# A change to a kernel

A Trainium2 kernel in raw Bass. Each change is traced through the code before it is run; then its result is given, and at the end why.

## The inputs

From the reference program:

~~~python
D_MODEL = 1024
BATCH = 1
SEQ = 2048
DEPTH = 1
CTX_LEN = 256
GRID_W = 64
MIX_W = D_MODEL
HEAD_DIM = 64
ATT_W = MIX_W // 2
HYENA_W = MIX_W - ATT_W
N_HEADS = ATT_W // HEAD_DIM
N_KV_HEADS = 2
GQA_GROUP = N_HEADS // N_KV_HEADS
KV_W = N_KV_HEADS * HEAD_DIM
ATT_SCALE = HEAD_DIM ** -0.5
WINDOW = 128
Q_BLOCK = 128
NEG_INF = -1e30
ROPE_THETA = 10000.0
ROPE_PAIRS = HEAD_DIM // 4
HYENA_ORDER = 2
HYENA_PROJ_W = (HYENA_ORDER + 1) * HYENA_W
HYENA_BANDS = 16
HYENA_EMB = 2 * HYENA_BANDS + 1
HYENA_FILTER_HIDDEN = 64
SHORT_CONV = 3
DECAY_TARGET = 1e-2
FAST_DECAY_PCT = 0.3
SLOW_DECAY_PCT = 1.5
K_OFF = ATT_W
V_OFF = ATT_W + KV_W
HY_OFF = ATT_W + 2 * KV_W
PROJ_W = HY_OFF + HYENA_PROJ_W
N_GROUPS = 4
EXPERTS_PER_GROUP = 8
N_EXPERTS = N_GROUPS * EXPERTS_PER_GROUP
EXPERT_HIDDEN = D_MODEL // 2
TOP_K = 2
MOE_BLOCK = 128
EPS = 1e-6
kernel_name = 'hymba_swa_hyena_hmoe_dit_block'
~~~

The reference program's inputs, by name, type and shape:

~~~text
x: float32 [1, 2048, 1024]
c: float32 [1, 1024]
ctx: float32 [1, 256, 1024]
c_ctx: float32 [1024]
ada_w: float32 [1, 1024, 6144]
ada_b: float32 [1, 6144]
norm1_w: float32 [1, 1024]
w_in: float32 [1, 1024, 2304]
q_norm_w: float32 [1, 64]
k_norm_w: float32 [1, 64]
attn_sink: float32 [1, 8]
hy_conv_w: float32 [1, 3, 1536]
hy_conv_b: float32 [1, 1536]
hy_w1: float32 [1, 33, 64]
hy_b1: float32 [1, 64]
hy_w2: float32 [1, 64, 64]
hy_b2: float32 [1, 64]
hy_w3: float32 [1, 64, 2048]
hy_sin_freq: float32 [1, 2, 64]
hy_skip: float32 [1, 2, 512]
group_norm_w: float32 [1, 1024]
w_out: float32 [1, 1024, 1024]
norm2_w: float32 [1, 1024]
router_g_w: float32 [1, 1024, 4]
router_g_b: float32 [1, 4]
router_e_w: float32 [1, 1024, 32]
router_e_b: float32 [1, 32]
exp_w1: float32 [1, 32, 1024, 512]
exp_w3: float32 [1, 32, 1024, 512]
exp_w2: float32 [1, 32, 512, 1024]
~~~

## The kernel

This version passes the check below. Parts that the changes do not touch are left out, as marked.

~~~python
from contextlib import ExitStack, contextmanager
import numpy as np
import concourse.bass as bass
from concourse import mybir
F32 = mybir.dt.float32
F32R = mybir.dt.float32r
I32 = mybir.dt.int32
U32 = mybir.dt.uint32
ALU = mybir.AluOpType
ACT = mybir.ActivationFunctionType
AX = mybir.AxisListType
P = 128
D = 1024
T = 2048
C = 256
KT = D // P
NT = T // P
# ... lines 18 to 21 left out
Q = 16
NE = 32
NG, EPG = 4, 8
FH = 512
# ... lines 26 to 28 left out
LANE = 128
NL = HW // LANE
NOWHERE = 4095
CAP = T
LOT = 32
# ... lines 34 to 132 left out
class Env:
    def __init__(self, nc, stack, inputs, debug=False):
        self.nc, self.stack, self.i, self.debug = nc, stack, inputs, debug
        self.sems = {}
    def sem(self, name):
        assert name not in self.sems
        self.sems[name] = self.nc.alloc_semaphore(name=name)
        return self.sems[name]
    def stage(self, clear):
        @contextmanager
        def scope():
            with ExitStack() as st:
                yield st
            if clear:
                self.nc.clear_and_free_semaphores(list(self.sems.values()))
                self.nc.all_engine_barrier(sem_only=True)
                self.sems = {}
        return scope()
    def sb(self, stack, name, shape, dt=F32):
        return stack.enter_context(self.nc.sbuf_tensor("sb_" + name, shape, dt))
    def ps(self, stack, name, shape, dt=F32):
        return stack.enter_context(self.nc.psum_tensor("ps_" + name, shape, dt))
# ... lines 155 to 157 left out
class Chain:
    def __init__(self, eng, sem):
        self.eng, self.sem, self.n = eng, sem, 0
# ... lines 161 to 164 left out
    def wait(self, n=None):
        self.eng.wait_ge(self.sem, self.n if n is None else n)
PW = 256
def stage12(e, g):
# ... lines 169 to 173 left out
    CHUNKS = T // 512
# ... lines 175 to 177 left out
    EX, EA = 8, 6
# ... lines 179 to 182 left out
    with e.stage(clear=False) as st:
# ... lines 184 to 249 left out
        scaled = e.sem("s1_rows_scaled")
# ... lines 251 to 287 left out
        block = st.enter_context(nc.Block(no_gpsimd_drain=True))
# ... lines 289 to 293 left out
        def _(sp):
# ... lines 295 to 300 left out
            def load_x(t):
                if t >= 2:
                    sp.wait_ge(scaled, t - 1)
# ... lines 304 to 358 left out
        def _(pe):
# ... lines 360 to 377 left out
            def turn(t):
                pe.wait_ge(scaled, t + 1)
                if t == 0:
                    pe.wait_ge(cols_ok, 2)
                else:
                    pe.wait_ge(x_a, t)
                    if t > EX:
                        pe.wait_ge(x_v, t - EX)
                for k in range(KT):
                    ins = pe.transpose(tp[:, k, :], xn[:, t % 2, k * P:(k + 1) * P], g.ident[:, :])
                ins.then_inc(x_t, 1)
# ... lines 389 to 456 left out
        def _(act):
# ... lines 458 to 485 left out
            def scale(t):
# ... lines 487 to 489 left out
                act.activation(xn[:, t % 2, :], xr[:, t % 2, :], ACT.Identity, scale=rs[:, t % 2, :]).then_inc(scaled, 1)
            def turned_copy(t):
                dst, at = x_tile(t)
                act.wait_ge(x_t, t + 1)
                first = 4 if t >= EX else 0
                act.copy(dst[:, first:KT, at:at + P], tp[:, first:KT, :]).then_inc(x_a, 1)
# ... lines 496 to 527 left out
            for s in range(N + 2):
# ... lines 529 to 551 left out
                if s == 30:
                    act.wait_ge(ld_win, 16)
                    act.wait_ge(scaled, NX)
# ... lines 555 to 564 left out
        def _(ve):
# ... lines 566 to 575 left out
            for first in range(0, 2 * CHUNKS, 2):
                pair, layer = (first, first + 1), first // CHUNKS
# ... lines 578 to 614 left out
            def scale(t):
# ... lines 616 to 618 left out
                ve.tensor_scalar(xn[:, t % 2, :], xr[:, t % 2, :], rs[:, t % 2, :], None, ALU.mult).then_inc(scaled, 1)
# ... lines 620 to 674 left out
        def _(pool):
# ... lines 676 to 686 left out
            def root(t):
                pool.wait_ge(summed, t + 1)
                if t >= 2:
                    pool.wait_ge(scaled, t - 1)
                pool.tensor_scalar(ss[:, t % 2, :], ss[:, t % 2, :], 1.0 / D, EPS, ALU.mult, ALU.add).then_inc(pol, 1)
# ... lines 692 to 700 left out
def stage3(e, g):
# ... lines 702 to 704 left out
    CH = T // 512
# ... lines 706 to 719 left out
    with e.stage(clear=False) as st:
# ... lines 721 to 730 left out
        table = g.fwd[:, :, :, :].rearrange("p q r k -> p (q r k)")
# ... lines 732 to 761 left out
        e.sems["last_spectra_stored"] = g.last_spectra
        block = st.enter_context(nc.Block(no_gpsimd_drain=True))
# ... lines 764 to 772 left out
        def _(sp):
# ... lines 774 to 810 left out
        def _(pe):
# ... lines 812 to 814 left out
            def product(job):
# ... lines 816 to 826 left out
                else:
                    _, high, low, _ = rows(n + 1)
# ... lines 829 to 835 left out
            def turn_values(job):
                kind, _, n = job
# ... lines 838 to 854 left out
            def turn(ct):
                pe.wait_ge(conv, ct + 1)
                for b in range(4):
                    if ct >= 1:
                        pe.wait_ge(z_cp, 4 * ct + b - 3)
                    for a in range(4):
                        ins = pe.transpose(ap[:, b, a * P:(a + 1) * P], y[:, 4 * b + a::Q], g.ident[:, :])
                    ins.then_inc(h_tr, 1)
# ... lines 863 to 879 left out
        def _(act):
            def weights_high(n):
                act.wait_ge(ldw[n % 2], 16 * ((n + 1) // 2))
                act.copy(wh[:, n % 2, :, :], w[:, n % 2, :, :]).then_inc(w_hi, 1)
            def modulate(n):
                x, _, _, a = rows(n)
# ... lines 886 to 889 left out
            def rows_high(n):
                x, high, _, _ = rows(n)
# ... lines 892 to 895 left out
            def weigh(n):
                kind, _, _ = qk[n]
# ... lines 898 to 957 left out
        def _(ve):
            ch = Chain(ve, dve)
            ve.memset(eps[:, :], EPS).then_inc(zeroed, 1)
            def modulate(n):
                x, _, _, a = rows(n)
# ... lines 963 to 966 left out
            def rows_low(n):
                x, high, low, _ = rows(n)
                ve.wait_ge(h_hi, n)
                ve.tensor_tensor(low, x, high.bitcast(F32), ALU.subtract).then_inc(lo, 1)
            def weights_low(n):
                ve.wait_ge(w_hi, n)
                ve.tensor_tensor(wl[:, n % 2, :, :], w[:, n % 2, :, :], wh[:, n % 2, :, :].bitcast(F32), ALU.subtract).then_inc(w_lo, 1)
            def rotate(n):
                kind, _, c = qk[n]
# ... lines 976 to 1031 left out
            for n in range(CH):
                first, last = max(n * 512 - 1, 0), T if n == CH - 1 else n * 512 + 511
# ... lines 1034 to 1044 left out
        def _(pool):
# ... lines 1046 to 1060 left out
def stage4(e, g):
# ... lines 1062 to 1080 left out
    with e.stage(clear=True) as st:
# ... lines 1082 to 1090 left out
        sp_ = e.sb(st, "sp", [P, 4, 32, 32])
# ... lines 1092 to 1113 left out
        e.sems["hyena_last_tile_stored"] = g.last_hyena_tile
        dve = e.sem("s4_dve")
        block = st.enter_context(nc.Block(no_gpsimd_drain=True))
# ... lines 1117 to 1122 left out
        def evacuated(eng, s, j, n):
            u = use_of[s, j, n]
            eng.wait_ge(r_act if uses[u] == "a" else r_dve, nth[u])
        @block.sync
        def _(sp):
# ... lines 1128 to 1183 left out
            sp.dma_start(g.wo[:, 0:KT // 2, :], i["w_out"][0, 0:D // 2].rearrange("(k p) n -> p k n", p=P)).then_inc(ld_att, 16)
# ... lines 1185 to 1190 left out
        def _(pe):
# ... lines 1192 to 1196 left out
            def first(j, n):
                l, o = jobs[j]
                if o == 0 and n == 0 and l >= 1:
                    pe.wait_ge(ld_z[l % 3], 16)
                if o == 1 and n % 2 == 0:
                    pe.wait_ge(z_ok, 4 * (j - 2) + n // 2 + 1)
                b = bank("I", j, n)
                for a in range(2):
                    ins = pe.matmul(rg[:, b, 256 * a:256 * a + 256], zr[l % 3][:, 2 * n + a, :],
                                    fwd[:, 2 * n + a, :, :].rearrange("p r k -> p (r k)"), start=True, stop=True)
                ins.then_inc(r_mm, 1)
# ... lines 1208 to 1336 left out
        def _(act):
# ... lines 1338 to 1343 left out
            def first(j, n):
                u = use_of["I", j, n]
                act.wait_ge(r_mm, u + 1)
                act.copy(sp_[:, :, 4 * n:4 * n + 4, :].rearrange("p s m g -> p m s g"),
                         rg[:, u % NB, :].rearrange("p (m s g) -> p m s g", m=4, s=4)).then_inc(r_act, 1)
# ... lines 1349 to 1387 left out
        def _(ve):
# ... lines 1389 to 1435 left out
        def _(pool):
# ... lines 1437 to 1451 left out
        self.half, self.par = half + off // 2, off % 2
# ... lines 1453 to 1455 left out
def wait(eng, sem, value):
    if not (isinstance(value, int) and value <= 0):
        eng.wait_ge(sem, value)
# ... lines 1459 to 1461 left out
def stage5(e, g):
    nc, i = e.nc, e.i
    KEYS = C + 3 * P
    with e.stage(clear=False) as st:
# ... lines 1466 to 1496 left out
        xr = [e.sb(st, f"xres{b}", [P, D]) for b in range(2)]
        x2 = [e.sb(st, f"x2_{b}", [P, D]) for b in range(2)]
        xn = [e.sb(st, f"xn2_{b}", [P, D]) for b in range(2)]
        h2T = e.sb(st, "h2T", [P, KT, P])
        lg = e.sb(st, "lg", [P, 2, NG + NE])
# ... lines 1502 to 1504 left out
        powers = e.sb(st, "powers", [P, 3])
        selg = e.sb(st, "selg", [P, NG, EPG])
        pick = e.sb(st, "pick", [P, 2, 3, NE])
        pos = e.sb(st, "pos", [P, 2, NE])
        pxs = e.sb(st, "pxs", [P, 2, NE])
# ... lines 1510 to 1515 stand in the diff
        M = e.ps(st, "M", [P, 2, 512])
        R = M[:, 1, 0:P]
# ... lines 1518 to 1525 left out
        e.sems["hyena_last_rows_gated_stored"] = g.last_gated
# ... lines 1527 to 1537 left out
        ex = e.sem("s5_exponentials")
# ... lines 1539 to 1542 left out
        pv = e.sem("s5_values_product")
# ... lines 1544 to 1567 left out
        sc = [e.sem(f"s5_records_scattered{b}") for b in range(2)]
        st_x = [e.sem(f"s5_rows_stored{b}") for b in range(2)]
        dve = e.sem("s5_dve")
        ps = e.sem("s5_pool")
        ld_h = [e.sem(f"s5_hyena_rows_loaded{b}") for b in range(2)]
        n2d = e.sem("s5_residual_variance_inverted")
        counted = e.sem("s5_rows_counted")
# ... lines 1575 to 1580 stand in the diff
        later = [
                  (upper[:, :], i["upper"]), (rank8[:, :], i["rank8"]), (slot0[:, :], i["slot0"]),
                  (token[:, :], i["token"]),
# ... lines 1584 to 1587 left out
                  (g1[:, :], g.gate_dram[0:D].partition_broadcast(P))]
        order = [4 * (p % 2) + p // 2 for p in range(NH)]
        turns = [(0, 1), (2,), (3,), (4,), (5, 6), (7,), (8,), (9,)]
        @block.sync
# ... lines 1592 to 1597 stand in the diff
                    row, quarters = gate_rows(g)
                    sp.dma_start(row, g.gate_dram[D:2 * D].partition_broadcast(P)).then_inc(ld_lead, 16)
                    for q in range(4):
                        sp.dma_start(quarters[q * (P // 4):(q + 1) * (P // 4), :],
                                     g.gate_dram[D + q * (D // 4):D + (q + 1) * (D // 4)].partition_broadcast(P // 4)).then_inc(ld_lead, 16)
# ... lines 1603 to 1610 left out
                if scores:
                    b = t.back(-1)
                    if b.n == 0:
                        sp.dma_start(wo[:, KT // 2:, :], i["w_out"][0, D // 2:].rearrange("(k p) n -> p k n", p=P)).then_inc(ld_wo, 16)
                        sp.wait_ge(g.last_gated, 16)
                if values:
                    wait(sp, res, t.n - 1)
                    sp.dma_start(xr[t.par][:, :], i["x"][0, bass.ds(t.n * P, P), :]).then_inc(ld_x[t.par], 16)
# ... lines 1619 to 1621 left out
                if route:
                    b = t.back(2)
                    sp.wait_ge(res, b.n + 1)
                    sp.dma_start(e.out[0, bass.ds(b.n * P, P), :], x2[b.par][:, :]).then_inc(st_x[b.par], 16)
                    sp.wait_ge(xnd, b.n + 1)
                    sp.dma_start(g.xn_dram[bass.ds(b.n * P, P), :], xn[b.par][:, :]).then_inc(st_x[b.par], 16)
                if t.n == 0:
                    queries()
                if scores:
                    b = t.back(-1)
                    wait(sp, t1, b.n - 1)
                    sp.dma_start(mix[b.par][:, 1, :], g.hyo_dram[bass.ds(b.n * P, P), :]).then_inc(ld_h[b.par], 16)
# ... lines 1634 to 1640 left out
            for b in range(2):
                sp.wait_ge(st_x[b], 32 * (NT // 2))
            sp.wait_ge(ld_lead, 16 * 10)
        @block.gpsimd
        def _(pool):
            carry = g.carry
            pool.memset(fill, NOWHERE).then_inc(setup, 1)
            pool.memset(carry[:, :], 0.0).then_inc(setup, 1)
# ... lines 1649 to 1651 left out
            pool.dma_start(g.table.rearrange("(p a) c -> p (a c)", p=P), fill).then_inc(filled, 16)
            pool.wait_ge(filled, 16)
            def do(ins):
                ins.then_inc(ps, 1)
                pool.wait_ge(ps, 1)
                pool.sem_clear(ps)
            def rsqrt(y, v, n):
                return pool.tensor_tensor(y, v, powers[:, 1:1 + n], ALU.pow)
            def step(t, scores, values, project, route, place):
                pl = t.back(3)
                b = pl.par
                def picks():
                    wait(pool, sc[b], 32 * pl.half)
# ... lines 1665 to 1667 left out
                    pool.wait_ge(rt1, pl.n + 1)
# ... lines 1669 to 1686 left out
                if place:
                    def weights():
                        pool.wait_ge(gex, pl.n + 1)
# ... lines 1690 to 1693 left out
                        do(pool.tensor_tensor(rec[:, b, 1, 1:2].bitcast(F32), rec[:, b, 0, 1:2].bitcast(F32), r4[:, b, 5:6],
                                              ALU.mult))
                    if pl.n == NT - 1:
                        pool.wait_ge(pxr, pl.n + 1)
                        pool.sem_inc(passed_p, 1)
                        do(pool.tensor_tensor(carry[:, :], pxs[:, 1, :], carry[:, :], ALU.add))
# ... lines 1700 to 1704 left out
                    else:
                        weights()
                        pool.wait_ge(pxr, pl.n + 1)
# ... lines 1708 to 1713 stand in the diff
                        do(pool.tensor_tensor(pos[:, :, :], pick[:, b, 0:2, :],
                                              pxs[:, 0:1, :].broadcast_to([P, 2, NE]), ALU.mult))
                        n = NE
# ... lines 1717 to 1719 left out
                        pool.tensor_copy(idx[:, b, :], pos[:, :, 0:1].rearrange("p a b -> p (a b)")).then_inc(rec_ok, 1)
                        pool.wait_ge(rec_ok, pl.n + 1)
                        pool.sem_inc(passed_p, 1)
                    for k in range(2):
                        pool.indirect_dma_start(g.table[0:NE * CAP, :],
# ... lines 1725 to 1730 stand in the diff
                    do(pool.tensor_scalar(nw[:, 1, :], ms[:, t.par, :], 1.0 / HW, EPS, ALU.mult, ALU.add))
                    rsqrt(nw[:, 0, :], nw[:, 1, :], 2).then_inc(mxr, 1)
            pipeline(pool, step)
            for b in range(2):
                pool.wait_ge(sc[b], 32 * (NT // 2 - b))
        @block.tensor
        def _(pe):
            pe.wait_ge(setup, 6)
            def step(t, scores, values, project, route, place):
                nx, pj, ro, pl = t.back(-1), t.back(1), t.back(2), t.back(3)
# ... lines 1741 to 1776 left out
                def tile_values(half, chunks=range(5)):
# ... lines 1778 to 1787 left out
                    if a == 4:
                        ins.then_inc(pv, 1)
# ... lines 1790 to 1803 left out
                def prefix():
                    pe.wait_ge(picked, pl.n + 1)
# ... lines 1806 to 1826 left out
                if t.n == NT:
# ... lines 1828 to 1834 left out
                    pe.wait_ge(pxr, pl.n + 1)
# ... lines 1836 to 1838 left out
                if t.n > NT:
# ... lines 1840 to 1842 left out
                    if route:
                        pe.wait_ge(pxr, pl.n + 1)
# ... lines 1845 to 1853 left out
                if place:
                    pe.wait_ge(pxr, pl.n + 1)
# ... lines 1856 to 1888 left out
        def _(act):
            def step(t, scores, values, project, route, place):
                nx, pj, ro, pl = t.back(-1), t.back(1), t.back(2), t.back(3)
# ... lines 1892 to 1908 left out
                def weights_high(k):
                    if k == KT // 2:
                        act.wait_ge(ld_wo, 16)
                    act.activation(woh[:, k, :], wo[:, k, :], ACT.Identity, scale=g.cols[:, C_GN + k:C_GN + k + 1])\
                       .then_inc(wo_hi, 1)
# ... lines 1914 to 1919 left out
                def square_rows():
                    act.wait_ge(res, ro.n + 1)
                    wait(act, sqa, min(ro.n + 2, NT) if isinstance(ro.n, int) else ro.n + 2)
                    wait(act, xnd, ro.n)
                    act.activation(xn[ro.par][:, :], x2[ro.par][:, :], ACT.Square, accum_out=n2[:, 3:4]).then_inc(sq2, 1)
                def weigh_groups():
                    act.wait_ge(picked, pl.n + 1)
                    act.activation(gexp[:, pl.par, :], lg[:, pl.par, 0:NG], ACT.Exp, bias=r4[:, pl.par, 0:1],
                                   accum_out=r4[:, pl.par, 4:5])
                    act.activation(r4[:, pl.par, 5:6], r4[:, pl.par, 3:4], ACT.Exp).then_inc(gex, 1)
# ... lines 1930 to 1970 left out
                if values:
                    act.wait_ge(pv, 2 * t.n + 2)
# ... lines 1973 to 1989 left out
        def _(ve):
# ... lines 1991 to 1993 left out
            def do(ins):
                ins.then_inc(dve, 1)
                ve.wait_ge(dve, 1)
                ve.sem_clear(dve)
            def step(t, scores, values, project, route, place):
                nx, pj, ro, pl = t.back(-1), t.back(1), t.back(2), t.back(3)
# ... lines 2000 to 2051 left out
                def read_prefix():
                    ve.wait_ge(px, pl.n + 1)
                    wait(ve, rec_ok, pl.n)
                    if pl.n == NT - 1:
                        ve.wait_ge(based, 1)
                        ve.sem_inc(passed, 1)
                        ve.tensor_copy(pxs[:, 1, :], Rt[:, 96:96 + NE]).then_inc(pxr, 1)
# ... lines 2059 to 2061 left out
                        ve.tensor_copy(idx[:, pl.par, :], selg[:, 0, 0:2]).then_inc(placed, 1)
                    else:
                        ve.tensor_copy(pxs[:, :, :], Rt[:, 64:64 + 2 * NE].rearrange("p (a b) -> p a b", a=2)).then_inc(pxr, 1)
# ... lines 2065 to 2074 left out
                def read_logits():
                    ve.wait_ge(rt, ro.n + 1)
                    wait(ve, rec_ok, ro.n - 1)
                    ve.tensor_tensor(lg[:, ro.par, :], Rt[:, 0:NG + NE], rb[:, :], ALU.add).then_inc(lgd, 1)
# ... lines 2079 to 2083 left out
                def first_half():
                    ve.wait_ge(ld_x[pj.par], 16 * (pj.half + 1))
                    wait(ve, st_x[pj.par], 32 * pj.half)
# ... lines 2087 to 2177 left out
def stage6(e, g):
    nc, i = e.nc, e.i
    FT = FH // P
    PARTS = 4
    GR = P // LOT
    FQ = 2 * FH // GR
    DQ = D // GR
    MANY = 1 + (T - P) // LOT
    TILES = NE + 2 * T // LOT
    SLOTS = TILES + MANY + 4
    SPLIT = 2
    with e.stage(clear=True) as st:
        raw13 = [g.lead[:, 0:2 * KT * FH].rearrange("p (m k f) -> p m k f", m=2, k=KT), g.raw13_1]
        w2 = g.w2
        e.sb(st, "raw13_room", [P, 2, KT, FH])
        for b in range(2):
# ... lines 2194 to 2199 stand in the diff
        info = g.info
        rec = e.sb(st, "brec", [P, SLOTS, 2], I32)
        quarter = e.sb(st, "quarter", [P, 1])
# ... lines 2203 to 2209 stand in the diff
        sg = e.sb(st, "sg", [P, FH])
        gT = e.sb(st, "gT", [P, FT - SPLIT, P])
        gTh = e.sb(st, "gTh", [P, SPLIT, P], F32R)
        gTl = e.sb(st, "gTl", [P, SPLIT, P], F32R)
        y = e.sb(st, "by", [P, D])
        lh = e.sb(st, "lot_hidden", [P, FQ])
        ls = e.sb(st, "lot_silu", [P, 2, 2 * LOT])
        lg = e.sb(st, "lot_gated", [P, 2, 2 * LOT])
# ... lines 2218 to 2229 left out
        rl = e.sem("s6_records_loaded")
        gat = e.sem("s6_rows_gathered")
        scat_l = e.sem("s6_lot_rows_added")
        scat_m = e.sem("s6_main_rows_added")
        tt = e.sem("s6_rows_turned")
        xf_v = e.sem("s6_turned_scaled_v")
        xf_a = e.sem("s6_turned_scaled_a")
# ... lines 2237 to 2246 left out
        y_ok = e.sem("s6_output_ready")
# ... lines 2248 to 2250 left out
        lsd = e.sem("s6_lot_silu")
        lgd = e.sem("s6_lot_gated")
        lym = e.sem("s6_lot_output_product")
# ... lines 2254 to 2260 stand in the diff
        passed = e.sem("s6_waits_passed")
        passed_s = e.sem("s6_waits_passed_by_sync")
        passed_t = e.sem("s6_waits_passed_by_tensor")
        passed_a = e.sem("s6_waits_passed_by_scalar")
        passed_v = e.sem("s6_waits_passed_by_vector")
        out_rows, xn_rows = e.out[0], g.xn_dram
        xn_quarters = g.xn_dram.rearrange("t (a d) -> (t a) d", a=GR)
        out_quarters = e.out[0].rearrange("t (a d) -> (t a) d", a=GR)
        block = st.enter_context(nc.Block(no_gpsimd_drain=True))
        def span(eng, ex):
            many = eng.value_load(info[0:1, 0, bass.ds(ex, 1)], min_val=1, max_val=MANY)
# ... lines 2272 to 2284 stand in the diff
            one(NE - 1, 1, NE // 2 - 1, True)
            return eng.value_load(info[0:1, 2, NE - 1:NE], min_val=0, max_val=TILES - NE) + NE
        def flat(t):
            return t.rearrange("p k f -> p (k f)")
        def piece(t, part):
            return flat(t)[:, part * (KT * FH // PARTS):(part + 1) * (KT * FH // PARTS)]
        def split2(t, f):
            return piece(t[0], PARTS - SPLIT + f)
        def gate(n):
            return rec[:, bass.ds(n, 1), 1:2].rearrange("p a b -> p (a b)").bitcast(F32)
        def load13(eng, ex, par, m):
            src = i[("exp_w1", "exp_w3")[m]][0, bass.ds(ex, 1)].rearrange("a (k p) f -> p (a k) f", p=P)
            eng.dma_start(raw13[par][:, m, :, :], src).then_inc(ldw13[m][par], 16)
        def load2(eng, ex, par):
            src = i["exp_w2"][0, bass.ds(ex, 1)].rearrange("a (k p) f -> p (a k) f", p=P)
            eng.dma_start(w2[par][:, :, :], src).then_inc(ldw2[par], 16)
# ... lines 2301 to 2307 stand in the diff
                    ve.wait_ge(hi[m], ex * PARTS + part + 1)
                    ve.tensor_tensor(piece(low[m], part), piece(raw13[par][:, m], part), piece(high[m], part).bitcast(F32),
                                     ALU.subtract).then_inc(lo[m], 1)
            def scaled(n):
                ve.wait_ge(tt, n + 1)
                for k in range(4):
                    ins = ve.tensor_scalar(xf[:, k, :], tpp[:, 0, k, :], g.scale2[:, k:k + 1],
                                           g.mods[:, 0, 24 + k:25 + k], ALU.mult, ALU.add)
                ins.then_inc(xf_v, 1)
            def rows_low(n):
                for h in range(2):
                    ks = slice(4 * h, 4 * h + 4)
                    ve.wait_ge(xhi[h], n + 1)
                    ve.tensor_tensor(flat(xl[:, ks, :]), flat(xf[:, ks, :]), flat(xh[:, ks, :]).bitcast(F32), ALU.subtract)\
                      .then_inc(xok[h], 1)
            def lot(n, x, ex, par, half, before):
                ve.wait_ge(lsd, x + 1)
                ve.sem_inc(passed_v, 1)
                ve.tensor_tensor(lg[:, :, :], ls[:, :, :], gp[:, 0, 0:FQ].rearrange("p (c t) -> p c t", c=2)[:, :, 2 * LOT:],
                                 ALU.mult).then_inc(lgd, 1)
                scaled(n + 1)
                rows_low(n + 1)
                ve.wait_ge(lym, x + 1)
                ve.wait_ge(scat_l, 16 * x + 16)
                ve.sem_inc(passed_v, 1)
                ve.scalar_tensor_tensor(out=ly[:, :], in0=yp[:, 0, 0:DQ], scalar=gate(n), in1=g2q[:, :],
                                        op0=ALU.mult, op1=ALU.mult).then_inc(y_ok, 1)
            def main(n, ex, par, half, last, lots):
                for f in range(SPLIT):
                    ve.wait_ge(hi2, SPLIT * ex + f + 1)
                    ve.tensor_tensor(split2(low, f), w2[par][:, f, :], split2(high, f).bitcast(F32), ALU.subtract).then_inc(lo2, 1)
                if not last:
                    weights_low(ex + 1, 1 - par, 0, (0,))
                ve.wait_ge(sgd, ex + 1)
                ve.wait_ge(hm[1], ex + 1)
                for c in range(FT):
                    cs = slice(c * P, (c + 1) * P)
                    ve.tensor_tensor(sg[:, cs], sg[:, cs], hp[:, 1, cs], ALU.mult).then_inc(gd, 1)
                for c in range(SPLIT):
                    ve.wait_ge(gtc, 4 * ex + c + 1)
                    ve.tensor_tensor(gTl[:, c, :], gp[:, c % 2, 0:P], gTh[:, c, :].bitcast(F32), ALU.subtract).then_inc(gtl, 1)
                scaled(n + 1)
                if not last:
                    weights_low(ex + 1, 1 - par, 1, (0,))
                rows_low(n + 1)
                if not last:
                    weights_low(ex + 1, 1 - par, 0, range(1, PARTS))
                ve.wait_ge(scat_m, 16 * ex + 16)
                for part in range(2):
                    cs = slice(part * 512, (part + 1) * 512)
                    ve.wait_ge(ym, 2 * ex + part + 1)
                    ins = ve.scalar_tensor_tensor(out=y[:, cs], in0=yp[:, part, :], scalar=gate(n), in1=g2[:, cs],
                                                  op0=ALU.mult, op1=ALU.mult)
# ... lines 2361 to 2370 stand in the diff
            def weights_high(ex, par, half, m, parts):
                act.wait_ge(ldw13[m][par], 16 * (half + 1))
                for part in parts:
                    act.copy(piece(high[m], part), piece(raw13[par][:, m], part)).then_inc(hi[m], 1)
            def scaled(n):
                act.wait_ge(tt, n + 1)
                for k in range(4, KT):
                    ins = act.activation(xf[:, k, :], tpp[:, 1, k - 4, :], ACT.Identity,
                                         bias=g.mods[:, 0, 24 + k:25 + k], scale=g.scale2[:, k:k + 1])
                ins.then_inc(xf_a, 1)
# ... lines 2381 to 2385 left out
            def lot(n, x, ex, par, half, before):
                act.activation(spark[:, :], g.ident[0:1, 0:1], ACT.Silu)
                act.wait_ge(lhm, x + 2)
                act.sem_inc(passed_a, 1)
                act.copy(lh[:, :], hp[:, 0, 0:FQ]).then_inc(lhc, 1)
                act.wait_ge(ltt, x + 1)
                act.sem_inc(passed_a, 1)
                act.activation(ls[:, :, :], gp[:, 0, 0:FQ].rearrange("p (c t) -> p c t", c=2)[:, :, 0:2 * LOT], ACT.Silu)\
                   .then_inc(lsd, 1)
                scaled(n + 1)
                rows_high(n + 1)
            def main(n, ex, par, half, last, lots):
                def gated_copied(c):
                    act.wait_ge(gtt, 4 * ex + c + 1)
                    dst = gTh[:, c, :] if c < SPLIT else gT[:, c - SPLIT, :]
                    act.copy(dst, gp[:, c % 2, 0:P]).then_inc(gtc, 1)
                act.wait_ge(hm[0], ex + 1)
                act.activation(sg[:, :], hp[:, 0, :], ACT.Silu).then_inc(sgd, 1)
                act.wait_ge(ldw2[par], 16 * (half + 1))
                for f in range(SPLIT):
                    act.copy(split2(high, f), w2[par][:, f, :]).then_inc(hi2, 1)
                if not last:
                    weights_high(ex + 1, 1 - par, half + par, 0, range(PARTS - SPLIT))
                act.wait_ge(hm[1], ex + 1)
                if not last:
                    weights_high(ex + 1, 1 - par, half + par, 1, (0,))
                gated_copied(0)
                gated_copied(1)
                scaled(n + 1)
                gated_copied(2)
                gated_copied(3)
                rows_high(n + 1)
                if not last:
                    for f in range(SPLIT):
# ... lines 2420 to 2446 stand in the diff
            def lot(n, x, ex, par, half, before):
                gather(n + 2)
                pool.wait_ge(y_ok, n + 2)
                pool.sem_inc(passed, 1)
                pool.tensor_copy(rows_lot[:, :], rows(n)).then_inc(picked_lot, 1)
                pool.wait_ge(picked_lot, 2 * x + 1)
                pool.sem_inc(passed, 1)
                pool.tensor_scalar(rows_lot[:, :], rows_lot[:, :], float(GR), quarter[:, 0:1], ALU.mult, ALU.add).then_inc(picked_lot, 1)
                pool.wait_ge(picked_lot, 2 * x + 2)
                pool.wait_ge(scat_m, 16 * ex + 16)
                pool.wait_ge(scat_l, 16 * before + 16)
                pool.sem_inc(passed, 1)
                pool.indirect_dma_start(out_quarters, bass.IndirectOffsetOnAxis(ap=rows_lot[:, :], axis=0), ly[:, :], None,
                                        bounds_check=GR * T - 1, oob_is_err=False, compute_op=ALU.add).then_inc(scat_l, 16)
            def main(n, ex, par, half, last, lots):
                gather(n + 2)
                pool.wait_ge(y_ok, n + 2)
                pool.sem_inc(passed, 1)
                pool.tensor_copy(rows_out[:, :], rows(n)).then_inc(picked_out, 1)
                pool.wait_ge(picked_out, ex + 1)
                pool.wait_ge(scat_m, 16 * ex + 16)
                pool.wait_ge(scat_l, 16 * lots + 16)
# ... lines 2469 to 2485 stand in the diff
            for b in range(2):
                for m in range(2):
                    sp.sem_inc(ldw13[m][b], 16)
            sp.sem_inc(ldw2[0], 16)
            def records(ex, many, lots):
                with sp.If(many > 1):
                    with sp.Fori(0, many - 1) as b:
                        sp.wait_ge(rl, 16 * (lots + ex + b + 1))
                        lot = g.table[bass.ds(ex * CAP + P + b * LOT, LOT), :].unsqueeze(0).broadcast_to([GR, LOT, 2])
                        sp.dma_start(rec[:, bass.ds(lots + ex + b, 1), :].rearrange("p a b -> p (a b)"), lot).then_inc(rl, 16)
# ... lines 2496 to 2512 stand in the diff
                sp.sem_inc(passed_s, 1)
                for m in range(2):
                    sp.wait_ge(lo[m], PARTS * (ex + 1))
# ... lines 2516 to 2524 stand in the diff
            for k in range(2):
                sp.wait_ge(rl, 16 * (total + k + 1))
                sp.dma_start(rec[:, bass.ds(total + k, 1), :], g.table[NE * CAP:NE * CAP + P, :].unsqueeze(1)).then_inc(rl, 16)
        @block.tensor
# ... lines 2529 to 2535 stand in the diff
            def lot(n, x, ex, par, half, before):
                pe.wait_ge(xf_v, n + 1)
# ... lines 2538 to 2541 left out
                for k in range(KT):
                    for q in range(GR):
                        m, c = 2 * q // GR, 2 * q % GR // 2
                        ins = pe.matmul(hp[q * LOT:(q + 1) * LOT, 0, 0:FQ], xf[:, k, 0:LOT],
                                        raw13[par][:, m, k, c * FQ:(c + 1) * FQ], start=(k == 0), stop=(k == KT - 1),
                                        tile_position=(0, q * LOT), skip_group_check=True)
# ... lines 2548 to 2550 left out
                turn(n + 1, range(KT), True).then_inc(tt, 1)
# ... lines 2552 to 2557 left out
                pe.wait_ge(y_ok, n + 1)
# ... lines 2559 to 2565 left out
            def main(n, ex, par, half, last, lots):
                def hidden(m):
                    for k in range(KT):
                        if k % (KT // PARTS) == 0:
                            pe.wait_ge(lo[m], ex * PARTS + k // (KT // PARTS) + 1)
# ... lines 2571 to 2601 left out
                turn(n + 1, range(4), True)
                turn_gated(0)
                turn(n + 1, range(4, KT), False).then_inc(tt, 1)
                turn_gated(1)
                pe.wait_ge(ldw2[par], 16 * (half + 1))
                pe.wait_ge(y_ok, n + 1)
                pe.sem_inc(passed_t, 1)
                output_split(0)
                turn_gated(2)
                pe.wait_ge(gtl, SPLIT * ex + 2)
                turn_gated(3)
# ... lines 2613 to 2619 stand in the diff
def program(nc, inputs, out, debug=False):
    with ExitStack() as stack:
        e = Env(nc, stack, inputs, debug)
        e.out = out
        g = Shared()
        g.cols = e.sb(stack, "cols", [P, P])
        g.mods = e.sb(stack, "mods", [P, 2, 48])
        g.scale1 = e.sb(stack, "scale1", [P, 2, KT])
        g.scale2 = e.sb(stack, "scale2", [P, KT])
        g.ident = e.sb(stack, "ident", [P, P])
        g.filt_dram = e.dram("filt", [2, NL, Q, 2, P, LANE])
        g.gate_dram = e.dram("gate", [2 * D])
        g.hy_dram = e.dram("hy_in", [3, T, HW])
        mid = stack.enter_context(ExitStack())
        with nc.sbuf_tensor("sb_hTl", [P, KT, T], F32R, side="right") as g.hTl:
            pass
        g.hT = mid.enter_context(nc.sbuf_tensor("sb_hT", [P, KT, T], F32, side="right"))
        with nc.sbuf_tensor("sb_hcTl", [P, KT, C], F32R, side="right") as g.hcTl:
            pass
        g.hcT = mid.enter_context(nc.sbuf_tensor("sb_hcT", [P, KT, C], F32, side="right"))
        g.carry = e.sb(stack, "carry", [P, NE])
        g.first_piece = 2
        g.last_spectra = nc.alloc_semaphore(name="last_spectra_stored")
        with nc.sbuf_tensor("sb_hcTh", [P, KT, C], F32R) as g.hcTh:
            pass
        with nc.sbuf_tensor("sb_table_room", [P, Q, 2, P], F32):
            with nc.sbuf_tensor("sb_win", [P, 2, KT, PW], F32) as g.win:
                pass
            with nc.sbuf_tensor("sb_winl", [P, 2, KT, PW], F32R) as g.winl:
                with nc.sbuf_tensor("sb_winh", [P, 2, KT, PW], F32R) as g.winh:
                    pass
# ... lines 2651 to 2655 left out
        with ExitStack() as room:
            e.sb(room, "lead_room", [P, 10240])
            with nc.sbuf_tensor("sb_raw_wo", [P, KT, D], F32) as g.wo:
                pass
            for name in ("wol_room", "woh_room"):
                e.sb(room, name, [P, KT, D])
# ... lines 2662 to 2664 left out
        tables = stack.enter_context(ExitStack())
        g.fwd = e.sb(tables, "fwd4", [P, Q, 2, P])
        with nc.sbuf_tensor("sb_gate_room0", [P, Q, LANE], F32):
            with nc.sbuf_tensor("sb_zr0", [P, Q, LANE], F32) as g.zr0:
                with nc.sbuf_tensor("sb_gate_room1", [P, Q, LANE], F32):
                    with nc.sbuf_tensor("sb_yh", [P, 32, LANE], F32) as g.yh:
                        pass
        g.last_gated = nc.alloc_semaphore(name="hyena_last_rows_gated_stored")
        g.last_hyena_tile = nc.alloc_semaphore(name="hyena_last_tile_stored")
# ... lines 2674 to 2679 stand in the diff
        stage4(e, g)
        tables.close()
        g.lead = e.sb(stack, "lead", [P, 10240])
        with nc.sbuf_tensor("sb_raw13_1", [P, 2, KT, FH], F32) as g.raw13_1:
            with nc.sbuf_tensor("sb_w2_0", [P, FH // P, D], F32) as w2_0:
                with nc.sbuf_tensor("sb_w2_1", [P, FH // P, D], F32) as w2_1:
                    pass
# ... lines 2687 to 2692 stand in the diff
        stage5(e, g)
        att.close()
        stage6(e, g)
# ... lines 2696 to 2712 left out
~~~

## The check

Each version is built for the chip and then run in the instruction-level simulator with its race detector on. The run must end, and the outputs must be finite and agree with the reference within bounds. A version can fail by a data race, a semaphore race, a deadlock, NaN or inf, wrong values, a read of memory that it has not written, or a refusal by the build. The simulator fills memory that was never written with NaN and refuses most reads of bytes that still belong to an earlier tile.

## Change 1, to the kernel above

~~~diff
--- before.py
+++ after.py
@@ -1510,6 +1510,9 @@
         idx = e.sb(st, "idx", [P, 2, 2], I32)
         rec = e.sb(st, "rec", [P, 2, 2, 2], I32)
         base = e.sb(st, "slot_base", [P, NE])
+        first_rec = e.sb(st, "first_records", [P, 2], I32)
+        first_row = e.sb(st, "first_row_numbers", [P, 1], I32)
+        EARLY = NT - 3
         S = e.ps(st, "S", [P, 3 * 512])
         PT = e.ps(st, "PT", [P, 2, 512])
         OT = e.ps(st, "OT", [P, 2, 2, P])
@@ -1575,6 +1578,9 @@
         based = e.sem("s5_last_base_ready")
         placed = e.sem("s5_last_slots_ready")
         ld_lead = e.sem("s5_first_expert_loaded")
+        ld_first = e.sem("s5_first_records_loaded")
+        blanked = e.sem("s5_first_rows_cleared")
+        numbered = e.sem("s5_first_row_numbers_ready")
         passed = e.sem("s5_waits_passed_v")
         passed_p = e.sem("s5_waits_passed_p")
         block = st.enter_context(nc.Block(no_gpsimd_drain=True))
@@ -1592,6 +1598,9 @@
         def _(sp):
             def step(t, scores, values, project, route, place):
                 if t.n == NT:
+                    for b in range(2):
+                        sp.wait_ge(sc[b], 32 * ((EARLY + 1 - b) // 2))
+                    sp.dma_start(first_rec[:, :], g.table[0:P, :]).then_inc(ld_first, 16)
                     sp.wait_ge(pv, 2 * NT)
                     for m, name in enumerate(("exp_w1", "exp_w3")):
                         sp.dma_start(first_weights(g, m), i[name][0, 0].rearrange("(k p) f -> p k f", p=P)).then_inc(ld_lead, 16)
@@ -1708,6 +1717,8 @@
                         pool.sem_inc(passed_p, 1)
                         do(pool.tensor_tensor(pxs[:, 0, :], pxs[:, 0, :], carry[:, :], ALU.add))
                         do(pool.tensor_tensor(carry[:, :], pxs[:, 1, :], carry[:, :], ALU.add))
+                        if pl.n == EARLY - 1:
+                            do(pool.tensor_scalar(carry[:, 0:1], carry[:, 0:1], float(P), None, ALU.max))
                         if pl.n == NT - 2:
                             pool.tensor_tensor(base[:, :], carry[:, :], slot0[:, :], ALU.add).then_inc(based, 1)
                         do(pool.tensor_tensor(pxs[:, 0, :], pxs[:, 0, :], slot0[:, :], ALU.add))
@@ -1725,6 +1736,17 @@
                                                 bass.IndirectOffsetOnAxis(ap=idx[:, b, k:k + 1], axis=0),
                                                 rec[:, b, k, :], None, bounds_check=NE * CAP - 1,
                                                 oob_is_err=True).then_inc(sc[b] if pl.n < NT - 1 else g.last_records, 16)
+                if t.n == NT:
+                    pool.wait_ge(pv, 2 * NT)
+                    pool.memset(g.xg[:, :], 0.0).then_inc(blanked, 1)
+                    pool.wait_ge(ld_first, 16)
+                    pool.tensor_copy(first_row[:, :], first_rec[:, 0:1]).then_inc(numbered, 1)
+                    pool.wait_ge(blanked, 1)
+                    pool.wait_ge(numbered, 1)
+                    for b in range(2):
+                        pool.wait_ge(st_x[b], 32 * ((EARLY + 1 - b) // 2))
+                    pool.indirect_dma_start(g.xg[:, :], None, g.xn_dram[0:EARLY * P, :], bass.IndirectOffsetOnAxis(ap=first_row[:, :], axis=0),
+                                            bounds_check=EARLY * P - 1, oob_is_err=False).then_inc(g.first_rows, 16)
                 if values:
                     pool.wait_ge(sqa, t.n + 1)
                     pool.sem_inc(passed_p, 1)
@@ -2194,6 +2216,7 @@
             e.sb(st, f"w2_room{b}", [P, FT, D])
         e.sems["last_records_scattered"] = g.last_records
         e.sems["second_expert_w2_loaded"] = g.second_w2
+        e.sems["first_rows_gathered"] = g.first_rows
         high = [e.sb(st, f"w{1 + 2 * m}h", [P, KT, FH], F32R) for m in range(2)]
         low = [e.sb(st, f"w{1 + 2 * m}l", [P, KT, FH], F32R) for m in range(2)]
         g2, g2q = gate_rows(g)
@@ -2203,7 +2226,8 @@
         rows_in = e.sb(st, "rows_in", [P, 1], I32)
         rows_out = e.sb(st, "rows_out", [P, 1], I32)
         rows_lot = e.sb(st, "rows_lot", [P, 1], I32)
-        xg = e.sb(st, "xg", [P, D])
+        xg = g.xg
+        st.enter_context(nc.sbuf_tensor("sb_xg_room", [P, D], F32, side="right"))
         xf = e.sb(st, "bxf", [P, KT, P])
         xh = e.sb(st, "bxh", [P, KT, P], F32R)
         xl = e.sb(st, "bxl", [P, KT, P], F32R)
@@ -2254,7 +2278,6 @@
         picked_in = e.sem("s6_rows_in_picked")
         picked_out = e.sem("s6_rows_out_picked")
         picked_lot = e.sem("s6_lot_rows_out_picked")
-        clean = e.sem("s6_buffers_cleared")
         blank = e.sem("s6_records_cleared")
         nowhere = e.sem("s6_no_rows_named")
         quartered = e.sem("s6_quarters_numbered")
@@ -2272,13 +2295,21 @@
             lots = eng.value_load(info[0:1, 1, bass.ds(ex, 1)], min_val=0, max_val=TILES - NE)
             return many, lots
         def experts(eng, lot, main):
+            def first():
+                many, _ = span(eng, 0)
+                main(0, 0, 0, 0, False, 0)
+                with eng.If(many > 1):
+                    with eng.Fori(0, many - 1) as b:
+                        lot(b + 1, b, 0, 0, 0, 0)
             def one(ex, par, half, last):
                 many, lots = span(eng, ex)
                 with eng.If(many > 1):
                     with eng.Fori(0, many - 1) as b:
                         lot(lots + ex + b, lots + b, ex, par, half, lots)
                 main(lots + ex + many - 1, ex, par, half, last, lots + many - 1)
-            with eng.Fori(0, NE // 2 - 1) as pair:
+            first()
+            one(1, 1, 0, False)
+            with eng.Fori(1, NE // 2 - 1) as pair:
                 one(2 * pair, 0, pair, False)
                 one(2 * pair + 1, 1, pair, False)
             one(NE - 2, 0, NE // 2 - 1, False)
@@ -2301,7 +2332,6 @@
         @block.vector
         def _(ve):
             ve.memset(rec[:, :, :], NOWHERE).then_inc(blank, 1)
-            ve.memset(xg[:, :], 0.0).then_inc(clean, 1)
             ve.sem_inc(y_ok, 1)
             def weights_low(ex, par, m, parts):
                 for part in parts:
@@ -2361,10 +2391,12 @@
                 ins.then_inc(y_ok, 1)
                 if not last:
                     weights_low(ex + 1, 1 - par, 1, range(1, PARTS))
-            weights_low(0, 0, 0, range(PARTS))
+            weights_low(0, 0, 0, (0,))
+            scaled(0)
+            weights_low(0, 0, 0, (1,))
+            rows_low(0)
+            weights_low(0, 0, 0, range(2, PARTS))
             weights_low(0, 0, 1, range(PARTS))
-            scaled(0)
-            rows_low(0)
             experts(ve, lot, main)
         @block.scalar
         def _(act):
@@ -2420,27 +2452,26 @@
                         act.wait_ge(ysp, SPLIT * ex + f + 1)
                         weights_high(ex + 1, 1 - par, half + par, 0, (PARTS - SPLIT + f,))
                     weights_high(ex + 1, 1 - par, half + par, 1, range(1, PARTS))
-            for m in range(2):
-                weights_high(0, 0, 0, m, range(PARTS))
+            weights_high(0, 0, 0, 0, (0, 1))
             scaled(0)
             rows_high(0)
+            weights_high(0, 0, 0, 0, range(2, PARTS))
+            weights_high(0, 0, 0, 1, range(PARTS))
             experts(act, lot, main)
         @block.gpsimd
         def _(pool):
             for q in range(GR):
                 pool.memset(quarter[q * LOT:(q + 1) * LOT, :], q).then_inc(quartered, 1)
             pool.wait_ge(quartered, GR)
-            pool.wait_ge(clean, 1)
             pool.memset(rows_lot[:, :], NOWHERE).then_inc(nowhere, 1)
             def rows(n):
                 return rec[:, bass.ds(n, 1), 0:1].rearrange("p a b -> p (a b)")
             def gather(n):
                 pool.wait_ge(rl, 16 * (n + 2))
-                if not (isinstance(n, int) and n == 0):
-                    pool.wait_ge(tt, n)
+                pool.wait_ge(tt, n)
                 pool.sem_inc(passed, 1)
                 pool.tensor_copy(rows_in[:, :], rows(n)).then_inc(picked_in, 1)
-                pool.wait_ge(picked_in, n + 1)
+                pool.wait_ge(picked_in, n)
                 pool.sem_inc(passed, 1)
                 pool.indirect_dma_start(xg[:, :], None, xn_rows, bass.IndirectOffsetOnAxis(ap=rows_in[:, :], axis=0),
                                         bounds_check=T - 1, oob_is_err=False).then_inc(gat, 16)
@@ -2469,17 +2500,16 @@
                 pool.sem_inc(passed, 1)
                 pool.indirect_dma_start(out_rows, bass.IndirectOffsetOnAxis(ap=rows_out[:, :], axis=0), y[:, :], None,
                                         bounds_check=T - 1, oob_is_err=False, compute_op=ALU.add).then_inc(scat_m, 16)
-            gather(0)
-            gather(1)
             pool.wait_ge(nowhere, 1)
             pool.indirect_dma_start(y[:, :], None, xn_rows, bass.IndirectOffsetOnAxis(ap=rows_lot[:, :], axis=0),
                                     bounds_check=T - 1, oob_is_err=False).then_inc(scat_m, 16)
             pool.indirect_dma_start(ly[:, :], None, xn_quarters, bass.IndirectOffsetOnAxis(ap=rows_lot[:, :], axis=0),
                                     bounds_check=GR * T - 1, oob_is_err=False).then_inc(scat_l, 16)
+            gather(1)
             total = experts(pool, lot, main)
             pool.wait_ge(scat_m, 16 * NE + 16)
             pool.wait_ge(scat_l, 16 * (total - NE) + 16)
-            pool.wait_ge(gat, 16 * (total + 2))
+            pool.wait_ge(gat, 16 * (total + 1))
             pool.sem_inc(passed, 1)
         @block.sync
         def _(sp):
@@ -2496,17 +2526,25 @@
                 sp.wait_ge(rl, 16 * (lots + ex + many))
                 sp.dma_start(rec[:, bass.ds(lots + ex + many - 1, 1), :], g.table[bass.ds(ex * CAP, P), :].unsqueeze(1))\
                   .then_inc(rl, 16)
+            def first_records(many, lots):
+                sp.wait_ge(rl, 16)
+                sp.dma_start(rec[:, 0:1, :], g.table[0:P, :].unsqueeze(1)).then_inc(rl, 16)
+                with sp.If(many > 1):
+                    with sp.Fori(0, many - 1) as b:
+                        sp.wait_ge(rl, 16 * (b + 2))
+                        lot = g.table[bass.ds(P + b * LOT, LOT), :].unsqueeze(0).broadcast_to([GR, LOT, 2])
+                        sp.dma_start(rec[:, bass.ds(b + 1, 1), :].rearrange("p a b -> p (a b)"), lot).then_inc(rl, 16)
             first, second = span(sp, 0), span(sp, 1)
             sp.wait_ge(blank, 1)
             sp.wait_ge(g.last_records, 32)
             sp.sem_inc(passed_s, 1)
             sp.sem_inc(rl, 16)
             sp.sem_inc(lhm, 1)
-            records(0, *first)
+            first_records(*first)
             records(1, *second)
             sp.wait_ge(g.second_w2, 16)
             sp.sem_inc(ldw2[1], 16)
-            def next_weights(ex, par):
+            def next_weights(ex, par, lots_last=False):
                 records(ex + 2, *span(sp, ex + 2))
                 many, lots = span(sp, ex)
                 sp.wait_ge(lhm, lots + many)
@@ -2516,9 +2554,13 @@
                     sp.sem_inc(passed_s, 1)
                     load13(sp, ex + 2, par, m)
                 sp.wait_ge(ym, 2 * ex + 2)
+                if lots_last:
+                    sp.wait_ge(y_ok, many + 1)
                 sp.sem_inc(passed_s, 1)
                 load2(sp, ex + 2, par)
-            with sp.Fori(0, NE // 2 - 1) as pair:
+            next_weights(0, 0, True)
+            next_weights(1, 1)
+            with sp.Fori(1, NE // 2 - 1) as pair:
                 next_weights(2 * pair, 0)
                 next_weights(2 * pair + 1, 1)
             total = sp.value_load(info[0:1, 2, NE - 1:NE], min_val=0, max_val=TILES - NE) + NE
@@ -2529,7 +2571,7 @@
         def _(pe):
             def turn(n, ks, first):
                 if first:
-                    pe.wait_ge(gat, 16 * (n + 1))
+                    pe.wait_ge(gat, 16 * n)
                 for k in ks:
                     ins = pe.transpose(tpp[:, k // 4, k % 4, :], xg[:, k * P:(k + 1) * P], g.ident[:, :])
                 return ins
@@ -2613,7 +2655,8 @@
                 output_split(1)
                 for f in range(SPLIT, FT):
                     output(f)
-            turn(0, range(KT), True).then_inc(tt, 1)
+            pe.wait_ge(g.first_rows, 16)
+            turn(0, range(KT), False).then_inc(tt, 1)
             experts(pe, lot, main)
 class Shared:
     pass
@@ -2674,6 +2717,8 @@
         stage3(e, g)
         mid.close()
         att = stack.enter_context(ExitStack())
+        with nc.sbuf_tensor("sb_xg", [P, D], F32, side="right") as g.xg:
+            pass
         g.kT = att.enter_context(nc.sbuf_tensor("sb_kT", [2 * HD, NKV, T + 2 * P], F32, side="right"))
         g.v = att.enter_context(nc.sbuf_tensor("sb_v", [P, NT + 4, NKV * HD], F32, side="right"))
         g.hyo_dram = e.dram("hy_out", [T, HW])
@@ -2687,6 +2732,7 @@
         g.w2 = [w2_0, w2_1]
         g.second_w2 = nc.alloc_semaphore(name="second_expert_w2_loaded")
         g.last_records = nc.alloc_semaphore(name="last_records_scattered")
+        g.first_rows = nc.alloc_semaphore(name="first_rows_gathered")
         g.info = g.lead[:, 2 * KT * FH + D + D // 4:2 * KT * FH + D + D // 4 + 3 * NE].bitcast(I32).rearrange("p (a n) -> p a n", a=3)
         g.xn_dram = e.dram("xn", [T, D])
         g.table = e.dram("table", [NE * CAP + P, 2], I32)
~~~

### Trace

1. The hunks in diff order.
   - Stage 5 adds `first_rec` (8 bytes a partition), `first_row` (4 bytes) and `EARLY` = 13.
   - It adds semaphores `ld_first`, `blanked` and `numbered`.
   - Sync at t = 16 waits on `sc[b]` and loads `g.table[0:P]`.
   - Pool clamps `carry[:, 0:1]` to at least 128 after tile 12.
   - Pool at t = 16 clears `g.xg`, copies the row numbers and gathers from `xn_dram[0:1664]`, raising `g.first_rows`.
   - Stage 6 registers `first_rows`, takes `g.xg` with a right-side room, and drops `clean` and the memset of `xg`.
   - `experts` runs expert 0 main first and lots after, expert 1 next, and the loop from pair 1.
   - The vector and scalar prologues are reordered.
   - `gather(0)` goes, and the `picked_in` and `gat` counts fall by one.
   - Sync gets `first_records` and a `y_ok` wait; `turn` waits `gat` at 16n; `xg` is placed before `kT`.

2. Does the load of the first records see tiles 0 to 12 complete? `32 * ((EARLY + 1 - b) // 2)` gives 224 for b=0 (tiles 0,2,..,12) and 192 for b=1 (1,..,11). Each tile adds two scatters of 16. Tile 13 also raises `sc[1]`, but `picks` waits `sc[b]` at 32*6 = 192 before it, so its increments cannot stand in for tile 11's. The counts are exact.

3. Can tile 13's scatter touch table rows 0 to 127 while sync reads them? Its issue at t = 16 precedes pool's wait on `ld_first`, so the two overlap. After tile 12, `carry` column 0 is raised to 128, and tile 13 takes its base from it, so its expert 0 rows start at 128. Other experts start at 2048 and beyond. Addresses are disjoint. Tiles 14 and 15 come after pool's `ld_first` wait.

4. Is `pl.n == EARLY - 1` reached with a plain integer? Tile 12 is placed at t = 15. There `t.back(-1)` is 16, past the last tile, so `scores` is off and t = 15 cannot belong to a steady state with all five stages on. Steps 3 to 14 are that state, twelve steps or six pairs. The body of `pipeline` is left out; the printed flags put t = 15 in the tail.

5. Does the clamp upset later counts? With fewer than 128 records, the unused slots keep the `NOWHERE` fill, 4095, which fails both bounds checks. A count of 128 gives many = 1. Base for tile 15 is formed from the same `carry`. The lines filling `info` are left out; nothing printed uses another count.

6. Who reads the bytes of `g.xg` before pool clears them? It aliases the last 4096 bytes of `kT`. Pool waits `pv` at 32, and PE raises `pv` twice a tile, so 32 is tile 15's last values product. The score matmuls for tile 15 were issued by step 14, and the Trainium skill (TensorE page) says matmuls complete in program order. `kT` is dead.

7. Does the gather find its rows and offsets? `st_x[0]` at 224 and `st_x[1]` at 192 cover both stores of tiles 0 to 12. Tile 14's residual waits `st_x[0]` at 224 before its store, and tile 13's waits `st_x[1]` at 192, so no mixing. `blanked` and `numbered` order the memset and the copy before the DMA. Row numbers are below 1664 or 4095, and 4095 is skipped onto zeros. Pool may issue the indirect DMA; all operands lie in SBUF or DRAM.

8. Can t = 16 lock? Sync needs only scatters that pool issued by t = 15. Pool needs `pv` from PE step 15, `ld_first`, and stores issued at sync step 14. None needs pool step 16. It ends.

9. Is the room in stage 6 at the address of `g.xg`? `g.xg` is placed when `mid` is closed and the right side empty; `sb_xg_room` is placed after `att.close()`, again empty. Both are first on the right. The old left `xg` of equal size is gone.

10. Counts in stage 6: `rl` starts at 16, record 0 makes 32, lot b waits 16(b+2), and after expert 0 it stands at 16+16*many. `records(1)` waits 16*(many-1+1+1), equal. `gather(1)` is the first `gat` increment: `turn(1)` waits 16. Gathers 1 to total+1 give 16*(total+1). `picked_in` at n matches. `gather(1)` waits `tt` 1, after PE read `xg`, which itself follows `first_rows`.

11. Expert 0, main n = 0: y_ok goes 1 to 2, pool waits 2. Lot b has n = b+1, x = b; PE waits y_ok 2 for b = 0, so vector has emptied `yp`. `hp` bank 0 of the main was read before `gd`, which the gated transposes need. `gp` is consumed before the last output matmuls. PE's omitted waits at the start of `lot` are not needed for these orders.

12. Weight reuse: `lhm` at many is 1 + (many-1) lots, so raw13[0] is free before `load13(2)`. For `w2[0]`, `y_ok` at many+1 is 1 + 1 + (many-1), every lot's output read. With many = 1 it is 2, the main alone. Experts 1 and on have lots before main, so the old `ym` wait serves. The loop from pair 1 keeps `half` = pair, and expert 1's next load wait is 16*(0+1+1) = 32, the second load of raw13[0].

13. Accumulating scatters: lot 0 waits `scat_m` 16 only, so main 0's scatter-add may be in flight. Does it lose a sum? The Trainium skill (DMA page) warns of lost accumulates on the same bytes. One expert holds a token once, so main and lot rows differ; unused slots name no row. Expert 1's lots wait `scat_m` 32 and `scat_l` 16*(many-1)+16, and its main the same kind, so cross-expert sums are ordered. `ly` and `rows_lot` are guarded by `scat_l` 16x+16 through `y_ok`; the initial gather reading `rows_lot` for `y` finished before main 0's wait on `scat_m`.

14. Prologues: scalar makes hi[0] 1 and 2, then `scaled(0)`; vector takes hi 1, `scaled(0)`, hi 2, then `rows_low(0)` on `xhi`. Scalar's high rows need only `tt` and scaled halves. No cycle, and hi and lo still count in part order.

15. Weighing: every count meets its producers. The riskiest access is the read of `g.table[0:P]` beside tile 13's scatter, closed by the `ALU.max` with `float(P)` on `carry`; next is lot 0's add beside main 0's, closed by distinct tokens. A detector that took indirect writes by declared range would object, yet the paired scatters k = 0, 1 into that range already run unordered between themselves. The forecast is a pass, with a data race as the leading alternative.

Verdict before the run: it passes the check (chance of passing: 77 in 100).

### Result

The version failed with a data race.

~~~text
RaceCondition: Single-core race (core 0)
WRITE(sb_bxh) without proper synchronization with prior op READ(sb_idx) that updates last_records_scattered to 16, but this WRITE only waited on last_records_scattered >= 0 since its last clear or decrement (32 increments before that are not counted).
Prior Instruction I-10635 :  PL DMACopy out=[dt.int32@scr_table_set:[[2, 65536], [1, 2]]] in=[dt.int32@sb_rec_set+4:[[8, 128], [1, 2]], dt.int32@sb_idx_set+2:[[4, 128], [1, 1]], R[Pool_val_65535_10633]] queue=qPoolDynamic mode=Copy oob_is_err=True cce_op=AluOpType.bypass single_packet=False ant_dge_precooked=False  update:S[last_records_scattered]+=16
Current Instruction I-18055 : ACT TensorCopy wait:S[s6_turned_scaled_a]>=1 out=[dt.float32r@sb_bxh_set+512:[[1024, 128], [1, 512]]] in=[dt.float32@sb_bxf_set+512:[[1024, 128], [1, 512]]]  update:S[s6_turned_high1]++1
~~~

## Trying a fix

The message sets ScalarE's `TensorCopy` into `sb_bxh`, the second half of `rows_high(0)`, against a scatter from `sb_idx`. `sb_idx+2` and `sb_rec+4` mean b = 1, k = 0: tile 15's first scatter, whose increment makes `last_records_scattered` 16. The copy's own wait, `s6_turned_scaled_a` at 1, says nothing of it. Stage 6 reuses stage 5's bytes, and this scatter is deliberately left in flight.

Before, PE's `turn(0)` waited for `gather(0)`, which needed records loaded after sync's `last_records` wait of 32. Now `pe.wait_ge(g.first_rows, 16)` starts the chain, so nothing orders the copy.

ScalarE must see both scatters, count 32, before `rows_high(0)`. `rows_low(0)` follows through `xhi`, and the hidden products through that. Waiting on PE would hold back the early transposes too.

~~~diff
--- before.py
+++ after.py
@@ -2455,4 +2455,5 @@
             weights_high(0, 0, 0, 0, (0, 1))
             scaled(0)
+            act.wait_ge(g.last_records, 32)
             rows_high(0)
             weights_high(0, 0, 0, 0, range(2, PARTS))
~~~

Two scatters of 16 make exactly 32, both issued in stage 5, so the wait neither locks nor meets a later increment. The early gather, transposes and scaling keep their place; `bxh` and, through `xhi`, `bxl` come after the last reads of `idx` and `rec`. No space changes. The remaining risk is a fault hidden behind this one, chiefly lot 0's scatter-add beside main 0's, if a declared-range test is applied to `out`. Chance of passing: 76 in 100.

The patched version passed the check.

The pass confirms that the wait on `g.last_records` orders the copy; lot 0's scatter-add raised no objection either. The patched version was not run on a chip. It cures the fault and keeps the early gather, transposes and scaling. It holds back the splitting of the rows, and the weight splitting queued behind it on scalar and vector, until tile 15's scatters end. That the hidden products follow `xhi` rests partly on left-out waits.

## Why change 1 failed

A compute engine may write a buffer that an unfinished DMA reads only once it is ordered after that DMA's completion; the end of the stage that issued it, with `no_gpsimd_drain=True`, gives no such order. `idx` and `rec` come from `e.sb(st, ...)`, so stage 6 may take their bytes. Their protection was indirect: it rode on a wait meant for the records.

A chip could be harmed (not run). The Trainium skill's DMA page gives only the full completion semaphore as the sign that a DMA is done. An overwritten offset or record could send wrong data to the table. How likely the two overlap in time is not shown.

The trace in hindsight. Step 9 is where the check fell short. It asked only whether `sb_xg_room` matches `g.xg`, and never asked which stage 5 bytes the ordinary stage 6 buffers take over. Step 10 followed `first_rows` to `tt` and treated it as sound because the counts matched. It did not ask what the removed `gather(0)` had also guarded. Step 14 is false where it says that scalar's high rows need only `tt` and the scaled halves: they write `bxh`, so they also needed tile 15's scatters to be done.

The printed code shows the loss. `.then_inc(sc[b] if pl.n < NT - 1 else g.last_records, 16)` leaves two DMAs open at the end of stage 5, and `pe.wait_ge(g.first_rows, 16)` covers neither. The addresses cannot be summed from the printed lines, but the missing order can be read from them.

Step 15 named the table read and lot 0's add as the riskiest accesses, and its leading doubt about a race concerned indirect writes to a declared range. The message names neither, and the patched version passed with both left as they were. The counts in steps 2, 7, 10 and 12 hold on recount.

To carry over. When a change lets a later stage start work before a wait on DMAs left in flight, list the SBUF bytes that those DMAs read, offsets included, or write. Check that every engine write now made earlier, and every engine read of bytes that they write, is either clear of those bytes or ordered after their completion semaphore.
